# Retimed attention and FFN schedule, and a new split of the last down-projection and final normalisation

A Trainium2 kernel in Tile, reviewed for correctness before it was run.

## The reference

~~~python
import math
import jax, jax.numpy as jnp
from jax import lax
import numpy as np
D_MODEL = 1024
BATCH = 1
SEQ = 256
DEPTH = 2
HEAD_DIM = 64
D_MIX = D_MODEL
GROUP_W = D_MIX // 4
N_HEADS_A = GROUP_W // HEAD_DIM
N_HEADS_B = GROUP_W // HEAD_DIM
N_GROUPS_C = 4
N_GROUPS_D = 4
MOBA_BLOCK = 256
MOBA_TOPK = 3
QBLOCK = 128
ROPE_THETA = 500000.0
ROPE_DIM = HEAD_DIM // 4
SGU_CHUNK = 128
POOL_WINDOWS = (2, 4, 8, 16)
D_FF = 2816
CONV_WIDTH = 3
DN_ALPHA = (2 * DEPTH) ** 0.25
DN_BETA = (8 * DEPTH) ** -0.25
LN_EPS = 1e-5
IN_SIZES = (GROUP_W, GROUP_W, GROUP_W, GROUP_W, GROUP_W, GROUP_W, N_HEADS_B, GROUP_W, GROUP_W, GROUP_W)
IN_SPLITS = tuple(int(s) for s in np.cumsum(IN_SIZES)[:-1])
N_IN = int(sum(IN_SIZES))
kernel_name = "hybrid_moba_fox_sgu_pool_block"
def layer_norm(x, g, b):
    xf = x.astype(jnp.float32)
    mu = jnp.mean(xf, axis=-1, keepdims=True)
    var = jnp.mean(jnp.square(xf - mu), axis=-1, keepdims=True)
    return ((xf - mu) * lax.rsqrt(var + LN_EPS) * g.astype(jnp.float32) + b.astype(jnp.float32)).astype(x.dtype)
def to_heads(t, n_heads):
    b, s, _ = t.shape
    return t.reshape(b, s, n_heads, -1).transpose(0, 2, 1, 3)
def from_heads(t):
    b, h, s, d = t.shape
    return t.transpose(0, 2, 1, 3).reshape(b, s, h * d)
def rotary_tables(seq_len):
    pos = jnp.arange(seq_len, dtype=jnp.float32)
    inv_freq = ROPE_THETA ** (-jnp.arange(0, ROPE_DIM, 2, dtype=jnp.float32) / ROPE_DIM)
    ang = pos[:, None] * inv_freq[None, :]
    return jnp.cos(ang), jnp.sin(ang)
def partial_rotary(x, cos, sin):
    half = ROPE_DIM // 2
    cos = cos.astype(x.dtype)
    sin = sin.astype(x.dtype)
    x1 = x[..., :half]
    x2 = x[..., half:ROPE_DIM]
    return jnp.concatenate([x1 * cos - x2 * sin, x1 * sin + x2 * cos, x[..., ROPE_DIM:]], axis=-1)
def moba_attention(q, k, v):
    bsz, h, s, hd = q.shape
    s_pad = -(-s // MOBA_BLOCK) * MOBA_BLOCK
    pad = ((0, 0), (0, 0), (0, s_pad - s), (0, 0))
    q, k, v = jnp.pad(q, pad), jnp.pad(k, pad), jnp.pad(v, pad)
    nb = s_pad // MOBA_BLOCK
    n_sel = min(MOBA_TOPK, nb)
    scale = hd ** -0.5
    kb = k.reshape(bsz, h, nb, MOBA_BLOCK, hd)
    vb = v.reshape(bsz, h, nb, MOBA_BLOCK, hd)
    kbar = jnp.mean(kb.astype(jnp.float32), axis=3)
    gate = jnp.einsum('bhsd,bhnd->bhsn', q.astype(jnp.float32), kbar)
    q_blk = jnp.arange(s_pad) // MOBA_BLOCK
    fully_past = jnp.arange(nb)[None, :] < q_blk[:, None]
    gate = jnp.where(fully_past, gate, -jnp.inf)
    _, sel = lax.top_k(gate, n_sel)
    bi = jnp.arange(bsz)[:, None, None, None]
    hi = jnp.arange(h)[None, :, None, None]
    def one_chunk(n):
        start = n * QBLOCK
        blk = start // MOBA_BLOCK
        qc = lax.dynamic_slice_in_dim(q, start, QBLOCK, axis=2)
        selc = lax.dynamic_slice_in_dim(sel, start, QBLOCK, axis=2)
        valid = selc < blk
        ks = kb[bi, hi, selc]
        vs = vb[bi, hi, selc]
        s_sel = jnp.einsum('bhqd,bhqnjd->bhqnj', qc, ks).astype(jnp.float32) * scale
        s_sel = jnp.where(valid[..., None], s_sel, -jnp.inf).reshape(bsz, h, QBLOCK, n_sel * MOBA_BLOCK)
        k_own = lax.dynamic_slice_in_dim(k, blk * MOBA_BLOCK, MOBA_BLOCK, axis=2)
        v_own = lax.dynamic_slice_in_dim(v, blk * MOBA_BLOCK, MOBA_BLOCK, axis=2)
        s_own = jnp.einsum('bhqd,bhjd->bhqj', qc, k_own).astype(jnp.float32) * scale
        qpos = start + jnp.arange(QBLOCK)
        kpos = blk * MOBA_BLOCK + jnp.arange(MOBA_BLOCK)
        s_own = jnp.where(kpos[None, :] <= qpos[:, None], s_own, -jnp.inf)
        p = jax.nn.softmax(jnp.concatenate([s_sel, s_own], axis=-1), axis=-1)
        p_sel = p[..., :n_sel * MOBA_BLOCK].reshape(bsz, h, QBLOCK, n_sel, MOBA_BLOCK).astype(v.dtype)
        p_own = p[..., n_sel * MOBA_BLOCK:].astype(v.dtype)
        return (jnp.einsum('bhqnj,bhqnjd->bhqd', p_sel, vs)
                + jnp.einsum('bhqj,bhjd->bhqd', p_own, v_own))
    outs = lax.map(one_chunk, jnp.arange(s_pad // QBLOCK))
    out = outs.transpose(1, 2, 0, 3, 4).reshape(bsz, h, s_pad, hd)
    return out[:, :, :s]
def forgetting_attention(q, k, v, log_f):
    bsz, h, s, hd = q.shape
    scale = hd ** -0.5
    c = jnp.cumsum(log_f, axis=-1)
    kpos = jnp.arange(s)
    def one_block(n):
        start = n * QBLOCK
        qc = lax.dynamic_slice_in_dim(q, start, QBLOCK, axis=2)
        cq = lax.dynamic_slice_in_dim(c, start, QBLOCK, axis=2)
        logits = (jnp.einsum('bhqd,bhkd->bhqk', qc, k).astype(jnp.float32) * scale
                  + cq[..., :, None] - c[..., None, :])
        qpos = start + jnp.arange(QBLOCK)
        logits = jnp.where(kpos[None, :] <= qpos[:, None], logits, -jnp.inf)
        p = jax.nn.softmax(logits, axis=-1).astype(v.dtype)
        return jnp.einsum('bhqk,bhkd->bhqd', p, v)
    outs = lax.map(one_block, jnp.arange(s // QBLOCK))
    return outs.transpose(1, 2, 0, 3, 4).reshape(bsz, h, s, hd)
def causal_spatial_gating(u, v, ln_g, ln_b, w_s, b_s):
    bsz, s, width = v.shape
    g = N_GROUPS_C
    c = width // g
    vn = layer_norm(v.reshape(bsz, s, g, c), ln_g.reshape(g, c), ln_b.reshape(g, c))
    vc = vn.reshape(bsz, s // SGU_CHUNK, SGU_CHUNK, g, c)
    causal = jnp.tril(jnp.ones((SGU_CHUNK, SGU_CHUNK), dtype=bool))
    w = jnp.where(causal[None], w_s, jnp.zeros_like(w_s))
    mixed = jnp.einsum('gts,bnsgc->bntgc', w, vc) + b_s.T[None, None, :, :, None]
    return u * mixed.reshape(bsz, s, width)
def multiscale_pool(p, w_g, scale):
    bsz, s, width = p.shape
    g = len(POOL_WINDOWS)
    c = width // g
    pg = p.reshape(bsz, s, g, c).astype(jnp.float32)
    cs = jnp.concatenate([jnp.zeros((bsz, 1, g, c), jnp.float32), jnp.cumsum(pg, axis=1)], axis=1)
    t = jnp.arange(s)
    outs = []
    for gi, win in enumerate(POOL_WINDOWS):
        cs_g = cs[:, :, gi]
        lo = jnp.maximum(t + 1 - win, 0)
        window_sum = cs_g[:, 1:] - cs_g[:, lo]
        count = jnp.minimum(t + 1, win).astype(jnp.float32)
        outs.append(window_sum / count[None, :, None] - pg[:, :, gi])
    pooled = jnp.stack(outs, axis=2).astype(p.dtype)
    mixed = jnp.einsum('bsgc,gcd->bsgd', pooled, w_g)
    return mixed.reshape(bsz, s, width) * scale
def hybrid_mixer(x, w_in, b_forget, sgu_ln_g, sgu_ln_b, sgu_w, sgu_b, pool_w, pool_scale, w_o, cos, sin):
    z = x @ w_in
    aq, ak, av, bq, bk, bv, bf, cu, cv, dp = jnp.split(z, IN_SPLITS, axis=-1)
    ya = moba_attention(partial_rotary(to_heads(aq, N_HEADS_A), cos, sin),
                        partial_rotary(to_heads(ak, N_HEADS_A), cos, sin),
                        to_heads(av, N_HEADS_A))
    log_f = jax.nn.log_sigmoid((bf + b_forget).astype(jnp.float32)).transpose(0, 2, 1)
    yb = forgetting_attention(to_heads(bq, N_HEADS_B), to_heads(bk, N_HEADS_B),
                              to_heads(bv, N_HEADS_B), log_f)
    yc = causal_spatial_gating(jax.nn.gelu(cu, approximate=False), jax.nn.gelu(cv, approximate=False),
                               sgu_ln_g, sgu_ln_b, sgu_w, sgu_b)
    yd = multiscale_pool(dp, pool_w, pool_scale)
    y = jnp.concatenate([from_heads(ya), from_heads(yb), yc, yd], axis=-1)
    return y @ w_o
def conv_gated_ffn(x, w_up, conv_w, conv_b, w_down):
    h = x @ w_up
    h = lax.conv_general_dilated(h, conv_w[:, None, :], window_strides=(1,),
                                 padding=[(CONV_WIDTH - 1, 0)],
                                 dimension_numbers=('NWC', 'WIO', 'NWC'),
                                 feature_group_count=h.shape[-1]) + conv_b
    gate, val = jnp.split(h, 2, axis=-1)
    return (jax.nn.silu(gate) * val) @ w_down
def setup_inputs(seed: int = 0) -> dict:
    key = jax.random.key(seed)
    ks = jax.random.split(key, 20)
    L = DEPTH
    nrm = jax.random.normal
    f32 = jnp.float32
    ch = GROUP_W // N_GROUPS_D
    return {
        'x': nrm(ks[0], (BATCH, SEQ, D_MODEL), f32),
        'w_in': nrm(ks[1], (L, D_MODEL, N_IN), f32) * D_MODEL ** -0.5,
        'b_forget': 3.0 + 0.1 * nrm(ks[2], (L, N_HEADS_B), f32),
        'sgu_ln_g': 1.0 + 0.05 * nrm(ks[3], (L, GROUP_W), f32),
        'sgu_ln_b': 0.02 * nrm(ks[4], (L, GROUP_W), f32),
        'sgu_w': nrm(ks[5], (L, N_GROUPS_C, SGU_CHUNK, SGU_CHUNK), f32) * SGU_CHUNK ** -0.5,
        'sgu_b': 1.0 + 0.1 * nrm(ks[6], (L, N_GROUPS_C, SGU_CHUNK), f32),
        'pool_w': nrm(ks[7], (L, N_GROUPS_D, ch, ch), f32) * ch ** -0.5,
        'pool_scale': 1.0 + 0.1 * nrm(ks[8], (L, GROUP_W), f32),
        'w_o': nrm(ks[9], (L, D_MIX, D_MODEL), f32) * D_MIX ** -0.5 * DN_BETA,
        'ln1_g': 1.0 + 0.05 * nrm(ks[10], (L, D_MODEL), f32),
        'ln1_b': 0.02 * nrm(ks[11], (L, D_MODEL), f32),
        'w_up': nrm(ks[12], (L, D_MODEL, 2 * D_FF), f32) * D_MODEL ** -0.5,
        'conv_w': nrm(ks[13], (L, CONV_WIDTH, 2 * D_FF), f32) * CONV_WIDTH ** -0.5,
        'conv_b': 0.02 * nrm(ks[14], (L, 2 * D_FF), f32),
        'w_down': nrm(ks[15], (L, D_FF, D_MODEL), f32) * D_FF ** -0.5 * DN_BETA,
        'ln2_g': 1.0 + 0.05 * nrm(ks[16], (L, D_MODEL), f32),
        'ln2_b': 0.02 * nrm(ks[17], (L, D_MODEL), f32),
    }
def reference(x, w_in, b_forget, sgu_ln_g, sgu_ln_b, sgu_w, sgu_b, pool_w, pool_scale, w_o,
              ln1_g, ln1_b, w_up, conv_w, conv_b, w_down, ln2_g, ln2_b):
    cos, sin = rotary_tables(x.shape[1])
    for l in range(DEPTH):
        y = hybrid_mixer(x, w_in[l], b_forget[l], sgu_ln_g[l], sgu_ln_b[l], sgu_w[l], sgu_b[l],
                         pool_w[l], pool_scale[l], w_o[l], cos, sin)
        x = layer_norm(DN_ALPHA * x + y, ln1_g[l], ln1_b[l])
        y = conv_gated_ffn(x, w_up[l], conv_w[l], conv_b[l], w_down[l])
        x = layer_norm(DN_ALPHA * x + y, ln2_g[l], ln2_b[l])
    return x
_drawn_inputs = setup_inputs
def setup_inputs(seed=0):
    import zlib
    import numpy as np
    out = dict(_drawn_inputs(seed))
    spreads = {}
    factors = {'b_forget': 64.0,
     'sgu_ln_g': 8.0,
     'sgu_ln_b': 33.377,
     'sgu_b': 3.328,
     'pool_scale': 2.709,
     'conv_b': 6.606}
    for name, (base, spread) in spreads.items():
        noise = np.random.default_rng([zlib.crc32(name.encode()), seed]).standard_normal(out[name].shape)
        drawn = base * np.exp(spread * noise) if base else spread * noise
        out[name] = __import__('jax').numpy.asarray(drawn.astype(out[name].dtype))
    for name, factor in factors.items():
        out[name] = (out[name] * factor).astype(out[name].dtype)
    return out
~~~

## The kernel before

This version passed the check below.

~~~python
import math
from contextlib import ExitStack, nullcontext
import concourse.bass as bass
import concourse.tile as tile
from concourse import mybir
from concourse._compat import with_exitstack
F32 = mybir.dt.float32
F32R = mybir.dt.float32r
BF16 = mybir.dt.bfloat16
AF = mybir.ActivationFunctionType
ALU = mybir.AluOpType
P = 128
S = 256
DM = 1024
DEPTH = 2
NKT = DM // P
DFF = 2816
NPAIR = DFF // P
HD = 64
ALPHA = (2 * DEPTH) ** 0.25
LN_EPS = 1e-5
SCALE = HD ** -0.5
MASK = -(2.0**100)
RAWS = 5
LOWS = 10
HIGHS = 12
AHEAD = 6
URGENT = 400
NCALM = 1
CALM = 4
REACH_O = 6
REACH_D = 6
ORDERED = ("vector", "scalar")
NTOK = 2
WARM = 8
HALVES = ((0, 512), (512, 512))
THREE = ((0, 512), (512, 256), (768, 256))
SPANS = ((0, P), (P, 2 * P))
SKEW = ((9, 4), (9, 4))
WU = 1040
W2 = 4
YB = 8
Z_ORDER = (2, 1, 3, 4, 5, 0)
O_ORDER = (0, 2, 6, 7, 4, 5, 1, 3)
LEAD = 5
LATE = O_ORDER[4:]
TURN_O = (6,)
TURN_D = (6, 8)
DOWN_AFTER = {j: (j - 1,) for j in range(7, NPAIR - 2)}
DOWN_AFTER.update({4: (0, 1), 5: (2, 3), 6: (4, 5), NPAIR - 1: (NPAIR - 3, NPAIR - 2), NPAIR: (NPAIR - 1,)})
CW_COS, CW_SIN, CW_WIN, CW_ID, CW_TRI, CW_MASK = 0, 256, 512, 548, 676, 932
CW = 1188
@with_exitstack
def hybrid_block(ctx, tc, x, xT, wA1, wA3, wZ, wO, wU, wD, lnp, vecs, sguwT, sgub, scalep, convp, poolw, consts, out):
    nc = tc.nc
    ctx.enter_context(nc.allow_low_precision("float32r parts of an exact split"))
    cpool = ctx.enter_context(tc.tile_pool(name="cpool", bufs=1))
    wpool = ctx.enter_context(tc.tile_pool(name="wpool", bufs=2))
    apool = ctx.enter_context(tc.tile_pool(name="apool", bufs=2))
    ppool = ctx.enter_context(tc.tile_pool(name="ppool", bufs=8, space=bass.MemoryType.PSUM))
    def psum():
        return ppool.tile([P, 512], F32, tag="ps", name="ps")
    cst = cpool.tile([P, CW], F32, name="cst")
    cos = cst[:, CW_COS:CW_COS + 256]
    sin = cst[:, CW_SIN:CW_SIN + 256]
    ident = cst[:, CW_ID:CW_ID + P]
    start = cst[:, CW_WIN:CW_WIN + 32].rearrange("p (g t) -> p g t", g=2)
    wins, means = cst[:, CW_WIN + 32:CW_WIN + 34], cst[:, CW_WIN + 34:CW_WIN + 36]
    tri = cst[:, CW_TRI:CW_TRI + 256]
    mask = cst[:, CW_MASK:CW_MASK + 256]
    neghalf = cpool.tile([P, 8], F32, name="neghalf")
    stream = []
    index = {}
    def plan(key, src, width):
        index[key] = len(stream)
        stream.append((src, width))
    for l in range(DEPTH):
        for i in range(4):
            plan((l, "A1", i), wA1[l, i], 1024)
        for i in range(2):
            plan((l, "A3", i), wA3[l, i], 1040)
        for i in Z_ORDER:
            for c in range(2):
                plan((l, "Z", 2 * i + c), wZ[l, 2 * i + c], 1024)
        for kt in O_ORDER:
            plan((l, "O", kt), wO[l, kt], 1024)
        for j in range(NPAIR + 4):
            if j < NPAIR:
                for c in range(2):
                    plan((l, "U", j, c), wU[l, j, c], 1024)
            for kt in DOWN_AFTER.get(j, ()):
                plan((l, "D", kt), wD[l, kt], 1024)
    units = {}
    loaded = {}
    done = {"dma": 0, "split": 0}
    depth = [1]
    reach = [0]
    behind = [None]
    def fence():
        return tc.issue_after(behind[0].ins) if behind[0] is not None else nullcontext()
    def load_one(pieces=1):
        i = done["dma"]
        src, width = stream[i]
        raw = wpool.tile([P, WU], F32, tag="wr", name="wr", bufs=RAWS)
        n = width // pieces
        for p in range(pieces):
            nc.sync.dma_start(raw[:, p * n:(p + 1) * n], src[:, p * n:(p + 1) * n])
        loaded[i] = raw
        done["dma"] += 1
    def split_one(pieces=1):
        i = done["split"]
        width = stream[i][1]
        while done["dma"] <= i:
            load_one(pieces)
        raw = loaded.pop(i)
        h = wpool.tile([P, WU], F32R, tag="wh", name="wh", bufs=HIGHS)
        lo = wpool.tile([P, WU], F32R, tag="wl", name="wl", bufs=LOWS)
        n = width // pieces
        for p in range(pieces):
            ps = slice(p * n, (p + 1) * n)
            nc.scalar.copy(h[:, ps], raw[:, ps])
            with fence():
                nc.vector.tensor_sub(lo[:, ps], raw[:, ps], h[:, ps].bitcast(F32))
        units[i] = (h, lo)
        done["split"] += 1
        while done["dma"] < min(done["split"] + depth[0], len(stream)):
            load_one()
    def weights(key):
        i = index[key]
        ahead = reach[0]
        while done["split"] <= min(i + ahead, len(stream) - 1):
            split_one()
        return units[i]
    xTb = cpool.tile([P, NKT, 2, S], F32R, name="xT")
    xTh, xTl = xTb[:, :, 0, :], xTb[:, :, 1, :]
    x_sb = [None, None]
    def load_x():
        for m in range(2):
            x_sb[m] = apool.tile([P, DM], F32, tag=f"x{m}", name=f"x{m}", bufs=1)
            for n in range(2):
                nc.sync.dma_start(x_sb[m][:, 512 * n:512 * n + 512], x[m * P:(m + 1) * P, 512 * n:512 * n + 512])
    def load_xT(k0, kn):
        ks = slice(k0, k0 + kn)
        xt = apool.tile([P, 2, S], F32, tag="w2", name="xt", bufs=W2)
        xv = xt[:, :kn, :]
        nc.sync.dma_start(xv, xT[:, ks, :])
        return ks, xv
    def split_xT(ks, xv):
        nc.scalar.copy(xTh[:, ks, :], xv)
        nc.vector.tensor_sub(xTl[:, ks, :], xv, xTh[:, ks, :].bitcast(F32))
    idle = apool.tile([P, 512], F32, tag="w2", name="idle", bufs=W2).bitcast(BF16)[:, 0:512]
    nc.vector.memset(idle, 0.0)
    warm = psum()
    first = load_xT(0, 1)
    load_one(2)
    for i in range(WARM):
        nc.tensor.matmul(warm, idle[:, :P], idle, start=(i == 0), stop=(i == WARM - 1))
    second = load_xT(1, 1)
    split_xT(*first)
    split_one(2)
    split_xT(*second)
    for k0, kn in ((2, 2), (4, 2), (6, 2)):
        split_xT(*load_xT(k0, kn))
        split_one()
    nc.gpsimd.memset(neghalf, -0.5)
    weights((0, "A1", 3))
    reach[0] = LEAD
    depth[0] = RAWS
    def load_consts(o, e):
        nc.sync.dma_start(cst[:, o:e], consts[:, o:e])
    nlx = cpool.tile([P, 2, P], F32, name="nlx")
    nc.gpsimd.memset(nlx, 0.0)
    fq = [cpool.tile([P, S], F32, name=f"fq{h}") for h in range(2)]
    fk = [cpool.tile([P, S], F32, name=f"fk{h}") for h in range(2)]
    def pick_heads(i):
        for hh in range(2):
            o = HD - HD * hh
            for t, r, one in ((fq[hh], o, 1 / SCALE), (fk[hh], o + 32, -1 / SCALE)):
                nc.gpsimd.memset(t[r:r + 32, :], 0.0)
                nc.gpsimd.affine_select(out=t[r:r + 32, :], in_=t[r:r + 32, :], pattern=[[0, S]],
                                        compare_op=ALU.not_equal, fill=one, base=-(2 * i + hh), channel_multiplier=1)
    pick_heads(0)
    coef = cpool.tile([P, 8, 8], F32, name="coef")
    for i, c in enumerate((1 / 15, 1 / 13, 1 / 11, 1 / 9, 1 / 7, 1 / 5, 1 / 3, 1.0)):
        nc.gpsimd.memset(coef[:, i], c)
    def bcast_rows(src, n):
        return bass.AP(tensor=src.tensor, offset=src.offset, ap=[[0, P], [1, n]])
    lay = {}
    def load_layer(l):
        d = {}
        d["vec"] = apool.tile([P, 516], F32, tag="vec", name="vec", bufs=1)
        nc.sync.dma_start(d["vec"], bcast_rows(vecs[l], 516))
        d["scale"] = apool.tile([P, 2], F32, tag="scale", name="scale")
        nc.sync.dma_start(d["scale"], scalep[l])
        d["sb"] = apool.tile([P, 2, P], F32, tag="sb", name="sb", bufs=1)
        for g in range(2):
            row = sgub[l, g]
            nc.sync.dma_start(d["sb"][g * HD:(g + 1) * HD],
                              bass.AP(tensor=row.tensor, offset=row.offset, ap=[[0, HD], [P, 2], [1, P]]))
        d["sw"] = apool.tile([P, 4, P], F32, tag="sw", name="sw", bufs=1)
        nc.sync.dma_start(d["sw"], sguwT[l])
        nc.gpsimd.affine_select(out=d["sw"], in_=d["sw"], pattern=[[0, 4], [1, P]], compare_op=ALU.is_ge,
                                fill=0.0, base=0, channel_multiplier=-1)
        d["pw"] = apool.tile([P, 2, P], F32, tag="pw", name="pw", bufs=1)
        nc.sync.dma_start(d["pw"], poolw[l])
        lay[l] = d
    def load_conv(l):
        cv = apool.tile([P, 4, 2 * NPAIR], F32, tag="conv", name="conv", bufs=1)
        nc.sync.dma_start(cv, convp[l])
        lay[l]["conv"] = cv
    def load_ln(l, which):
        t = apool.tile([P, 2, DM], F32, tag="lnp", name="lnp", bufs=1)
        row = lnp[l, which]
        nc.sync.dma_start(t, bass.AP(tensor=row.tensor, offset=row.offset, ap=[[0, P], [DM, 2], [1, DM]]))
        return t
    recent = {"vector": None, "scalar": None}
    class Recorded:
        def __init__(self, name):
            self.name, self.engine = name, getattr(nc, name)
        def __getattr__(self, op):
            def call(*a, **k):
                ins = getattr(self.engine, op)(*a, **k)
                recent[self.name] = ins
                return ins
            return call
    vector, scalar = Recorded("vector"), Recorded("scalar")
    def urgent(f):
        def g(*a, **k):
            with ExitStack() as es:
                es.enter_context(tc.high_priority(offset=URGENT))
                for e in ORDERED:
                    if recent[e] is not None:
                        es.enter_context(tc.issue_after(recent[e].ins))
                return f(*a, **k)
        return g
    class Norm:
        def __init__(self, m, final):
            self.m, self.final, self.last = m, final, final and m == 1
            self.step = 256 if self.last else 512
            self.st = apool.tile([P, 4, 6], F32, tag="lnst", name="lnst")
            self.tv = {}
        @urgent
        def part(self, o, w, acc):
            r = x_sb[self.m]
            vector.scalar_tensor_tensor(r[:, o:o + w], r[:, o:o + w], ALPHA, acc[:, :w], op0=ALU.mult, op1=ALU.add)
            for c in range(o, o + w, self.step):
                vector.bn_stats(self.st[:, c // self.step, :], r[:, c:c + self.step])
        @urgent
        def finish(self, ln, between=None):
            r, m = x_sb[self.m], self.m
            mv = apool.tile([P, 4], F32, tag="mv", name="mv")
            vector.bn_aggr(mv[:, 0:2], self.st[:, :DM // self.step, :].rearrange("p a b -> p (a b)"))
            vector.tensor_scalar(mv[:, 2:3], mv[:, 1:2], LN_EPS, None, op0=ALU.add)
            nc.gpsimd.tensor_tensor(mv[:, 3:4], mv[:, 2:3], neghalf[:, 0:1], op=ALU.pow)
            if between is not None:
                between()
            vector.scalar_tensor_tensor(r, r, mv[:, 0:1], ln[:, 0, :], op0=ALU.subtract, op1=ALU.mult)
            for i, (o, w) in enumerate(((0, 640), (640, 384)) if self.last else HALVES):
                ns = slice(o, o + w)
                behind[0] = vector.scalar_tensor_tensor(r[:, ns], r[:, ns], mv[:, 3:4], ln[:, 1, ns],
                                                        op0=ALU.mult, op1=ALU.add)
                if self.final:
                    (nc.sync, nc.scalar)[i % 2].dma_start(out[m * P:(m + 1) * P, ns], r[:, ns])
        def where(self, n):
            return slice(4 * n, 4 * n + 4), slice(self.m * P, (self.m + 1) * P)
        @urgent
        def high(self, n):
            r = x_sb[self.m]
            tp = psum()
            for k in range(4):
                nc.tensor.transpose(tp[:, k * P:(k + 1) * P], r[:, 512 * n + k * P:512 * n + (k + 1) * P], ident)
            self.tv[n] = tp.rearrange("p (k t) -> p k t", k=4)
            ks, ms = self.where(n)
            scalar.copy(xTh[:, ks, ms], self.tv[n])
        @urgent
        def low(self, n):
            ks, ms = self.where(n)
            vector.tensor_sub(xTl[:, ks, ms], self.tv[n], xTh[:, ks, ms].bitcast(F32))
        def turn(self, n):
            self.high(n)
            self.low(n)
    def mixer(l, norm2):
        d = lay[l]
        vec = d["vec"]
        yT = {}
        def result(kt, src):
            yh = apool.tile([P, S], F32R, tag="yh", name="yh", bufs=YB)
            yl = apool.tile([P, S], F32R, tag="yl", name="yl", bufs=YB)
            scalar.copy(yh, src)
            vector.tensor_sub(yl, src, yh.bitcast(F32))
            yT[kt] = (yh, yl)
        V, VN = [], []
        zf = apool.tile([P, 2, 4], F32, tag="zf", name="zf")
        def tokens(key, ms, between=None):
            wd, nk = {"A1": (512, 2), "A3": (260, 4)}[key]
            accs = {m: psum() for m in ms}
            for k in range(NKT):
                h, lo = weights((l, key, k // nk))
                o = (k % nk) * wd
                wh, wl = h[:, o:o + wd], lo[:, o:o + wd]
                for m in ms:
                    a, t = accs[m][:, :wd], slice(m * P, (m + 1) * P)
                    nc.tensor.matmul(a, xTh[:, k, t], wh, start=(k == 0), stop=False)
                    nc.tensor.matmul(a, xTh[:, k, t], wl, start=False, stop=False)
                    if len(ms) > 1:
                        nc.tensor.matmul(a, xTl[:, k, t], wh, start=False, stop=(k == NKT - 1))
            if len(ms) == 1:
                if between is not None:
                    between()
                for k in range(NKT):
                    h = weights((l, key, k // nk))[0]
                    o = (k % nk) * wd
                    nc.tensor.matmul(a, xTl[:, k, t], h[:, o:o + wd], start=False, stop=(k == NKT - 1))
            return [accs[m] for m in ms]
        @urgent
        def value_results(accs):
            for acc in accs:
                v = apool.tile([P, 512], F32, tag="v", name="v")
                scalar.copy(v, acc)
                V.append(v)
        gating_norm = {}
        zz = zf.rearrange("p m h -> p (m h)")
        @urgent
        def gate_results(accs):
            small = [apool.tile([P, 8], F32, tag=f"fg{i}", name="fg") for i in range(8)]
            nz, w, t1, s1, s2, pl, low, nlog = small
            for m, acc in enumerate(accs):
                vector.tensor_add(zf[:, m, :], acc[:, 256:260], vec[:, 512:516])
            vector.scalar_tensor_tensor(nz, zz, -1.0, zz, op0=ALU.mult, op1=ALU.min)
            for acc in accs:
                gv = apool.tile([P, 4, HD], F32, tag="tk", name="gv")
                scalar.activation(gv.rearrange("p g c -> p (g c)"), acc[:, :256], AF.Gelu)
                VN.append(gv)
            scalar.activation(w, nz, AF.Exp)
            st = apool.tile([P, 8, 6], F32, tag="sst", name="sst", bufs=1)
            mv = apool.tile([P, 8, 2], F32, tag="smv", name="smv", bufs=1)
            rs = apool.tile([P, 8], F32, tag="srs", name="srs", bufs=1)
            for m, gv in enumerate(VN):
                for g in range(4):
                    vector.bn_stats(st[:, 4 * m + g, :], gv[:, g, :])
                for g in range(4):
                    vector.bn_aggr(mv[:, 4 * m + g, :], st[:, 4 * m + g, :])
            vector.tensor_scalar(rs, mv[:, :, 1], LN_EPS, None, op0=ALU.add)
            nc.gpsimd.tensor_tensor(rs, rs, neghalf, op=ALU.pow)
            vector.tensor_scalar(t1, w, 2.0, None, op0=ALU.add)
            vector.tensor_scalar(low, zz, 0.0, None, op0=ALU.min)
            vector.reciprocal(t1, t1)
            vector.tensor_mul(s1, w, t1)
            vector.tensor_mul(s2, s1, s1)
            gating_norm.update(mv=mv, rs=rs, s1=s1, s2=s2, pl=pl, low=low, nlog=nlog)
        @urgent
        def normalise(ms, second):
            mv, rs = gating_norm["mv"], gating_norm["rs"]
            for m in ms:
                for c in range(4):
                    g, i = VN[m][:, c, :], 4 * m + c
                    if second:
                        vector.scalar_tensor_tensor(g, g, rs[:, i:i + 1], vec[:, 256 + HD * c:256 + HD * (c + 1)],
                                                    op0=ALU.mult, op1=ALU.add)
                    else:
                        vector.scalar_tensor_tensor(g, g, mv[:, i, 0:1], vec[:, HD * c:HD * (c + 1)],
                                                    op0=ALU.subtract, op1=ALU.mult)
        def forget_gates(part):
            g, t = nc.gpsimd, gating_norm
            s1, s2, pl, nlog = t["s1"], t["s2"], t["pl"], t["nlog"]
            if part == 0:
                g.tensor_mul(pl, s2, coef[:, 0])
            for i in ((1, 2, 3), (4, 5, 6))[part]:
                g.tensor_add(pl, pl, coef[:, i])
                g.tensor_mul(pl, pl, s2)
            if part == 0:
                return
            g.tensor_add(pl, pl, coef[:, 7])
            g.tensor_mul(pl, pl, s1)
            g.tensor_add(pl, pl, pl)
            g.tensor_sub(nlog, pl, t["low"])
            nv = nlog.rearrange("p (m h) -> p m h", m=2)
            for m in range(2):
                g.tensor_copy(nlx[:, m, :].rearrange("p (b c) -> p b c", b=4)[:, :, 0:4],
                              nv[:, m:m + 1, :].to_broadcast([P, 4, 4]))
        if norm2 is None:
            value_results(tokens("A1", (0, 1)))
            load_consts(CW_COS, CW_WIN)
            accs = tokens("A3", (0, 1))
            load_consts(CW_WIN, CW_TRI)
            load_consts(CW_TRI, CW)
        else:
            ln2 = norm2()
            reach[0] = AHEAD
            held = tokens("A1", (0,)), tokens("A3", (0,), lambda: ln2.turn(0))
            ln2.turn(1)
            value_results(held[0])
            value_results(tokens("A1", (1,)))
            accs = held[1] + tokens("A3", (1,))
        ordered = tc.manual_schedule(engines={mybir.EngineType.DVE, mybir.EngineType.Activation,
                                              mybir.EngineType.Pool})
        ordered.__enter__()
        gate_results(accs)
        @urgent
        def cumulate():
            ps = psum()
            nc.tensor.matmul(ps[:, :S], nlx[:, 0, :], tri, start=True, stop=False)
            nc.tensor.matmul(ps[:, P:S], nlx[:, 1, :], tri[:, 0:P], start=False, stop=True)
            for hh in range(2):
                o = HD - HD * hh
                scalar.copy(fk[hh][o:o + 32, :], ps[o:o + 32, :S])
                scalar.copy(fq[hh][o + 32:o + HD, :], ps[o + 32:o + HD, :S])
        gate_u = {}
        @urgent
        def gating_in(z_i):
            u = gate_u[0] = apool.tile([P, 2, 2, P], F32, tag="w2", name="u", bufs=W2)
            scalar.activation(u.rearrange("p a m t -> p (a m t)"), zacc[z_i], AF.Gelu)
        @urgent
        def gating():
            gate_u[1] = []
            for a in range(2):
                ps = psum()
                for m in range(2):
                    for c in range(2):
                        g = 2 * a + c
                        nc.tensor.matmul(ps[c * HD:(c + 1) * HD, m * P:(m + 1) * P], VN[m][:, g, :],
                                         d["sw"][:, g, :], start=True, stop=True)
                y = apool.tile([P, 2, P], F32, tag="yc", name="yc")
                vector.tensor_tensor(y, ps[:, :S].rearrange("p (m t) -> p m t", m=2),
                                        d["sb"][:, a:a + 1, :].to_broadcast([P, 2, P]), op=ALU.add)
                gate_u[1].append(y)
        @urgent
        def gating_out():
            u = gate_u[0]
            for a, y in enumerate(gate_u[1]):
                vector.tensor_mul(y, y, u[:, a])
                result(4 + a, y.rearrange("p m t -> p (m t)"))
        zacc = {}
        def feature(i, c):
            if c == 0:
                zacc[i] = psum()
            h, lo = weights((l, "Z", 2 * i + c))
            a = zacc[i][:, c * S:(c + 1) * S]
            for k in range(NKT):
                wh, wl = h[:, k * P:(k + 1) * P], lo[:, k * P:(k + 1) * P]
                nc.tensor.matmul(a, wh, xTh[:, k, :], start=(k == 0), stop=False)
                nc.tensor.matmul(a, wh, xTl[:, k, :], start=False, stop=False)
                nc.tensor.matmul(a, wl, xTh[:, k, :], start=False, stop=(k == NKT - 1))
        att = {}
        @urgent
        def copied(i, z_i):
            z = apool.tile([P, 512], F32, tag="w2", name="zrot", bufs=W2)
            scalar.copy(z, zacc[z_i])
            att[0, i] = {"z": z}
        @urgent
        def rotary(i, z_i):
            acc = zacc[z_i]
            z = att[0, i]["z"]
            qk = apool.tile([P, 2, S], F32, tag="w2", name="qk", bufs=W2)
            vector.tensor_mul(qk, acc.rearrange("p (a t) -> p a t", a=2), cos[:, None, :].to_broadcast([P, 2, S]))
            sw = apool.tile([P, 512], F32, tag="w2", name="swp", bufs=W2)
            vector.stream_shuffle(sw, z, [(q + 8) % 16 if q < 16 else q for q in range(32)])
            sw = sw.rearrange("p (a t) -> p a t", a=2)
            nc.gpsimd.tensor_mul(sw, sw, sin[:, None, :].to_broadcast([P, 2, S]))
            att[0, i] = {"qk": qk, "sw": sw}
        @urgent
        def rotated(i):
            t = att[0, i]
            vector.tensor_add(t["qk"], t["qk"], t["sw"])
        @urgent
        def forget(i, z_i):
            acc = zacc[z_i]
            for hh in range(2):
                rows = slice(hh * HD, (hh + 1) * HD)
                scalar.copy(fq[hh][rows, :], acc[rows, :S])
                scalar.copy(fk[hh][rows, :], acc[rows, S:])
            att[1, i] = {}
        @urgent
        def scores(mx, i):
            t = att[mx, i]
            nm = apool.tile([P, 2, 2], F32, tag="nm", name="nm")
            sm = t["sm"] = apool.tile([P, 2, 2], F32, tag="sm", name="sm")
            t["pr"] = [apool.tile([P, 384], F32, tag="pr", name="pr", bufs=4) for hh in range(2)]
            for hh, pr in enumerate(t["pr"]):
                if mx == 0:
                    rows = slice(hh * HD, (hh + 1) * HD)
                    q, k = t["qk"][rows, 0, :], t["qk"][rows, 1, :]
                else:
                    q, k = fq[hh], fk[hh]
                ps = psum()
                for m, (o, n) in enumerate(SPANS):
                    nc.tensor.matmul(ps[:, o:o + n], q[:, m * P:(m + 1) * P], k[:, 0:n], start=True, stop=True)
                for m, (o, n) in enumerate(SPANS):
                    vector.tensor_tensor_reduce(out=pr[:, o:o + n], in0=ps[:, o:o + n], in1=mask[:, 2 * P - n:],
                                                   op0=ALU.add, op1=ALU.min, scale=-SCALE, scalar=3e38,
                                                   accum_out=nm[:, hh, m:m + 1])
                for m, (o, n) in enumerate(SPANS):
                    scalar.activation(pr[:, o:o + n], pr[:, o:o + n], AF.Exp, bias=nm[:, hh, m:m + 1],
                                         scale=-1.0, accum_out=sm[:, hh, m:m + 1])
        @urgent
        def weighted(mx, i):
            t = att[mx, i]
            sm = t["sm"]
            for hh, pr in enumerate(t["pr"]):
                vector.reciprocal(sm[:, hh, :], sm[:, hh, :])
                for m, (o, n) in enumerate(SPANS):
                    vector.tensor_scalar(pr[:, o:o + n], pr[:, o:o + n], sm[:, hh, m:m + 1], None, op0=ALU.mult)
        @urgent
        def turned(mx, i):
            t = att[mx, i]
            t["pt"] = []
            for hh in range(2):
                tp = psum()
                for b in range(3):
                    nc.tensor.transpose(tp[:, b * P:(b + 1) * P], t["pr"][hh][:, b * P:(b + 1) * P], ident)
                pt = apool.tile([P, 384], F32, tag="pt", name="pt")
                scalar.copy(pt, tp[:, :384])
                t["pt"].append(pt)
        @urgent
        def values(mx, i):
            t = att[mx, i]
            yps = psum()
            for b, (o, n) in enumerate(((0, S), (P, P))):
                for hh in range(2):
                    vs = slice(256 * mx + HD * (2 * i + hh), 256 * mx + HD * (2 * i + hh + 1))
                    nc.tensor.matmul(yps[hh * HD:(hh + 1) * HD, o:o + n], V[b][:, vs],
                                     t["pt"][hh][:, b * S:b * S + n], start=(b == 0), stop=(b == 1))
            result(2 * mx + i, yps[:, :S])
        pool = {}
        @urgent
        def pooling(z_i):
            acc = zacc[z_i]
            W = 16 + S
            pp = apool.tile([P, 2, W], F32, tag="pp", name="pp", bufs=1)
            nc.gpsimd.memset(pp[:, :, 0:16], 0.0)
            scalar.copy(pp[:, :, 16:], acc.rearrange("p (a t) -> p a t", a=2))
            po = pool["po"] = apool.tile([P, 2, S], F32, tag="po", name="po", bufs=1)
            for g in range(2):
                scalar.mul(po[:, g, :], acc[:, g * S:(g + 1) * S], wins[:, g:g + 1])
            qq = apool.tile([P, 2, W], F32, tag="qq", name="qq", bufs=1)
            a2, a4, a8, a16 = qq, pp, qq[:, 1, :], pp[:, 1, :]
            nc.gpsimd.tensor_add(a2[:, :, 1:], pp[:, :, 1:], pp[:, :, :W - 1])
            nc.gpsimd.tensor_add(a4[:, :, 3:], a2[:, :, 3:], a2[:, :, 1:W - 2])
            nc.gpsimd.tensor_add(a8[:, 7:], a4[:, 1, 7:], a4[:, 1, 3:W - 4])
            nc.gpsimd.tensor_add(a16[:, 16:], a8[:, 16:], a8[:, 8:W - 8])
            pool["sums"] = a2[:, 0, :], a4[:, 0, :], a8, a16
        @urgent
        def pool_means():
            po = pool["po"]
            nc.gpsimd.tensor_mul(d["scale"], d["scale"], means)
            for i, total in enumerate(pool["sums"]):
                rows, g = slice(i % 2 * HD, (i % 2 + 1) * HD), i // 2
                nc.gpsimd.tensor_mul(total[rows, 16:32], total[rows, 16:32], start[rows, g, :])
                nc.gpsimd.tensor_sub(po[rows, g, :], total[rows, 16:], po[rows, g, :])
        @urgent
        def pool_out():
            ps = psum()
            for g in range(2):
                nc.tensor.matmul(ps[:, g * S:(g + 1) * S], d["pw"][:, g, :], pool["po"][:, g, :], start=True, stop=True)
            for g in range(2):
                yd = apool.tile([P, S], F32, tag="yc", name="yd")
                scalar.mul(yd, ps[:, g * S:(g + 1) * S], d["scale"][:, g:g + 1])
                result(6 + g, yd)
        oacc = {}
        def project(kt, ms, ns=(0, 1)):
            h, lo = weights((l, "O", kt))
            yh, yl = yT[kt]
            first, last = kt == O_ORDER[0], kt == O_ORDER[-1]
            for m in ms:
                t = slice(m * P, (m + 1) * P)
                for n in ns:
                    if (m, n) not in oacc:
                        oacc[m, n] = psum()
                    c = slice(512 * n, 512 * n + 512)
                    nc.tensor.matmul(oacc[m, n], yh[:, t], h[:, c], start=first, stop=False)
                    nc.tensor.matmul(oacc[m, n], yh[:, t], lo[:, c], start=False, stop=False)
                    nc.tensor.matmul(oacc[m, n], yl[:, t], h[:, c], start=False, stop=last)
        both = (0, 1)
        def lead(n):
            reach[0] = max(reach[0], n)
        feature(2, 0)
        forget_gates(0)
        feature(2, 1)
        copied(0, 2)
        rotary(0, 2)
        feature(1, 0)
        forget_gates(1)
        rotated(0)
        normalise(both, False)
        feature(1, 1)
        pooling(1)
        feature(3, 0)
        if norm2 is None:
            load_x()
        scores(0, 0)
        feature(3, 1)
        weighted(0, 0)
        forget(0, 3)
        normalise(both, True)
        pool_means()
        lead(LEAD + 1)
        feature(4, 0)
        cumulate()
        feature(4, 1)
        copied(1, 4)
        turned(0, 0)
        scores(1, 0)
        rotary(1, 4)
        values(0, 0)
        pick_heads(1)
        weighted(1, 0)
        feature(5, 0)
        rotated(1)
        pool_out()
        feature(5, 1)
        turned(1, 0)
        forget(1, 5)
        scores(0, 1)
        feature(0, 0)
        weighted(0, 1)
        values(1, 0)
        lead(LEAD + 2)
        feature(0, 1)
        turned(0, 1)
        scores(1, 1)
        gating()
        weighted(1, 1)
        lead(LEAD + 3)
        project(0, both)
        values(0, 1)
        gating_in(0)
        lead(LEAD + 4)
        project(2, both)
        turned(1, 1)
        gating_out()
        if l + 1 < DEPTH:
            pick_heads(0)
        lead(LEAD + 5)
        project(6, both)
        values(1, 1)
        project(7, both)
        ordered.__exit__(None, None, None)
        reach[0] = 0
        norms = [Norm(m, False) for m in both]
        load_conv(l)
        ln = load_ln(l, 0)
        for n in range(2):
            for kt in LATE:
                project(kt, (0,), (n,))
            norms[0].part(512 * n, 512, oacc[0, n])
        norms[0].finish(ln)
        reach[0] = REACH_O
        step = 0
        for n in range(2):
            for kt in LATE:
                project(kt, (1,), (n,))
                step += 1
                if step == len(LATE):
                    norms[1].part(0, 512, oacc[1, 0])
                if step == TURN_O[0]:
                    norms[0].turn(0)
        norms[0].high(1)
        def rest():
            norms[1].part(512, 512, oacc[1, 1])
            norms[1].finish(ln, lambda: norms[0].low(1))
            return norms[1]
        return rest
    def ffn(l, norm1):
        cv = lay[l]["conv"]
        skew, fill = SKEW[l]
        cut = HALVES if l + 1 < DEPTH else THREE
        acc = {}
        pss, toks, gs = {}, {}, {}
        def up_tokens(j, m):
            ps = psum()
            ms = slice(m * P, (m + 1) * P)
            for k in range(NKT):
                h, lo = weights((l, "U", j, k // 4))
                wh, wl = h[:, (k % 4) * S:(k % 4 + 1) * S], lo[:, (k % 4) * S:(k % 4 + 1) * S]
                a = ps[:, :S]
                nc.tensor.matmul(a, xTh[:, k, ms], wh, start=(k == 0), stop=False)
                nc.tensor.matmul(a, xTh[:, k, ms], wl, start=False, stop=False)
            return ps
        def up_tokens_rest(j, m, ps):
            ms, a = slice(m * P, (m + 1) * P), ps[:, :S]
            for k in range(NKT):
                h = weights((l, "U", j, k // 4))[0]
                nc.tensor.matmul(a, xTl[:, k, ms], h[:, (k % 4) * S:(k % 4 + 1) * S], start=False, stop=(k == NKT - 1))
            t = apool.tile([P, S], F32, tag="tk", name="tk")
            scalar.copy(t, ps[:, :S])
            toks[j, m] = t
        @urgent
        def turn(j, m):
            if m == 0:
                pss[j] = psum()
            for c in range(2):
                o = c * S + m * P
                nc.tensor.transpose(pss[j][:, o:o + P], toks[j, m][:, c * P:(c + 1) * P], ident)
        def up(j):
            z = pss[j] = apool.tile([P, 2 * S], F32, tag="w2", name="zup", bufs=W2)
            for c in range(2):
                h, lo = weights((l, "U", j, c))
                ps = psum()
                for k in range(NKT):
                    wh, wl = h[:, k * P:(k + 1) * P], lo[:, k * P:(k + 1) * P]
                    nc.tensor.matmul(ps, wh, xTb[:, k].rearrange("p a t -> p (a t)"), start=(k == 0), stop=False)
                    nc.tensor.matmul(ps[:, :S], wl, xTh[:, k, :], start=False, stop=(k == NKT - 1))
                joined(z[:, c * S:(c + 1) * S], ps)
        @urgent
        def joined(z, ps):
            scalar.copy(z, ps[:, S:])
            vector.tensor_add(z, z, ps[:, :S])
        @urgent
        def gate(j):
            ps = pss[j]
            t = apool.tile([P, 2, S], F32, tag="v", name="cva")
            for c in range(2):
                ch = j + c * NPAIR
                a = t[:, c, :]
                z = ps[:, c * S:(c + 1) * S]
                scalar.activation(a, z, AF.Identity, bias=cv[:, 3, ch:ch + 1], scale=cv[:, 2, ch:ch + 1])
                vector.scalar_tensor_tensor(a[:, 1:], z[:, :S - 1], cv[:, 1, ch:ch + 1], a[:, 1:],
                                               op0=ALU.mult, op1=ALU.add)
                vector.scalar_tensor_tensor(a[:, 2:], z[:, :S - 2], cv[:, 0, ch:ch + 1], a[:, 2:],
                                               op0=ALU.mult, op1=ALU.add)
            gate_t, val = t[:, 0, :], t[:, 1, :]
            scalar.activation(gate_t, gate_t, AF.Silu)
            vector.tensor_mul(val, gate_t, val)
            gh = apool.tile([P, S], F32R, tag="yh", name="gh", bufs=YB)
            gl = apool.tile([P, S], F32R, tag="yl", name="gl", bufs=YB)
            scalar.copy(gh, val)
            vector.tensor_sub(gl, val, gh.bitcast(F32))
            gs[j] = gh, gl
        def down(j, m, spans=None):
            h, lo = weights((l, "D", j))
            t = slice(m * P, (m + 1) * P)
            gh, gl = gs[j]
            for o, w in spans or HALVES:
                if (m, o) not in acc:
                    acc[m, o] = psum() if o % 512 == 0 else acc[m, o - 256][:, 256:]
                a, c = acc[m, o][:, :w], slice(o, o + w)
                nc.tensor.matmul(a, gh[:, t], h[:, c], start=(j == 0), stop=False)
                nc.tensor.matmul(a, gh[:, t], lo[:, c], start=False, stop=False)
                nc.tensor.matmul(a, gl[:, t], h[:, c], start=False, stop=(j == NPAIR - 1 and o + w in (512, DM)))
        ln1 = norm1()
        reach[0] = AHEAD
        ln = load_ln(l, 1)
        begun = [up_tokens(j, 0) for j in range(NTOK)]
        for j in range(NTOK):
            up_tokens_rest(j, 0, begun[j])
            ln1.turn(j)
            turn(j, 0)
        begun = [up_tokens(j, 1) for j in range(NTOK)]
        for j in range(NTOK):
            up_tokens_rest(j, 1, begun[j])
            if j > 0:
                turn(j - 1, 1)
                gate(j - 1)
        for j in range(NTOK, NPAIR):
            up(j)
            if j == NTOK:
                turn(NTOK - 1, 1)
                gate(NTOK - 1)
            gate(j)
            if j == NPAIR - 1:
                behind[0] = recent["vector"]
            if j >= NPAIR - NCALM:
                reach[0] = CALM
            for kt in DOWN_AFTER.get(j, ()):
                if kt < NPAIR - 2:
                    down(kt, 0)
                if kt < NPAIR - skew:
                    down(kt, 1)
        if l + 1 < DEPTH:
            load_layer(l + 1)
        late = list(range(NPAIR - skew, NPAIR))
        for kt in late[:fill]:
            down(kt, 1)
        final = l == DEPTH - 1
        norms = [Norm(m, final) for m in range(2)]
        for n in range(2):
            for kt in (NPAIR - 2, NPAIR - 1):
                down(kt, 0, ((512 * n, 512),))
            norms[0].part(512 * n, 512, acc[0, 512 * n])
        norms[0].finish(ln)
        reach[0] = REACH_D
        step = 0
        for span in cut:
            for kt in late[fill:]:
                down(kt, 1, (span,))
                step += 1
                if not final and step == TURN_D[0]:
                    norms[0].turn(0)
                if not final and step == TURN_D[1]:
                    norms[0].high(1)
            if span == cut[0]:
                norms[1].part(*span, acc[1, span[0]])
        def rest():
            for o, w in cut[1:]:
                norms[1].part(o, w, acc[1, o])
            norms[1].finish(ln, None if final else lambda: norms[0].low(1))
            return norms[1]
        return rest
    load_layer(0)
    norm2 = None
    for l in range(DEPTH):
        norm1 = mixer(l, norm2)
        norm2 = ffn(l, norm1)
    norm2()
def _constants(np):
    c = np.zeros((P, CW), np.float32)
    pos = np.arange(S, dtype=np.float64)
    half = HD // 8
    freq = 500000.0 ** (-np.arange(0, 2 * half, 2, dtype=np.float64) / (2 * half))
    ang = (pos[None, :].astype(np.float32) * freq[:, None].astype(np.float32)).astype(np.float64)
    cos, sin = np.ones((HD, S)), np.zeros((HD, S))
    cos[:half] = cos[half:2 * half] = np.cos(ang)
    sin[:half], sin[half:2 * half] = -np.sin(ang), np.sin(ang)
    for h in range(2):
        rows = slice(h * HD, (h + 1) * HD)
        c[rows, CW_COS:CW_COS + S], c[rows, CW_SIN:CW_SIN + S] = cos, sin
    c[:, CW_ID:CW_ID + P] = np.eye(P)
    i = np.arange(P)
    c[:, CW_TRI:CW_TRI + P] = i[:, None] <= i[None, :]
    c[:, CW_TRI + P:CW_TRI + 2 * P] = 1.0
    c[:, CW_MASK + P:CW_MASK + 2 * P] = np.where(i[None, :] <= i[:, None], 0.0, MASK)
    for g, win in enumerate((2, 4, 8, 16)):
        o = CW_WIN + (g // 2) * 16
        rows = slice((g % 2) * HD, (g % 2 + 1) * HD)
        c[rows, o:o + 16] = win / np.minimum(np.arange(16) + 1, win)
        c[rows, CW_WIN + 32 + g // 2], c[rows, CW_WIN + 34 + g // 2] = win, 1.0 / win
    return c
def _layout(np, a):
    L = DEPTH
    f = {k: np.asarray(v) for k, v in a.items()}
    w = f["w_in"].reshape(L, NKT, P, -1).transpose(0, 2, 1, 3)
    aq, ak, av, bq, bk, bv, bf, cu, cv, dp = np.split(w, list(np.cumsum([256] * 6 + [4] + [256] * 2)), axis=3)
    c = np.ascontiguousarray
    g1 = np.concatenate([av, bv], 3).reshape(L, P, 4, 2 * 512).transpose(0, 2, 1, 3)
    up = f["w_up"].reshape(L, NKT, P, 2, NPAIR, P)
    wU = up.transpose(0, 4, 3, 2, 1, 5).reshape(L, NPAIR, 2, P, -1).copy()
    tok = up[:, :, :, :, :NTOK].reshape(L, 2, 4, P, 2, NTOK, P)
    wU[:, :NTOK] = tok.transpose(0, 5, 1, 3, 2, 4, 6).reshape(L, NTOK, 2, P, -1)
    d = {
        "x": f["x"].reshape(S, DM),
        "xT": f["x"].reshape(S, NKT, P).transpose(2, 1, 0),
        "wA1": g1,
        "wA3": np.concatenate([cv, bf], 3).reshape(L, P, 2, 4 * 260).transpose(0, 2, 1, 3),
        "wZ": np.stack([t[..., i * P:(i + 1) * P].reshape(L, P, -1) for t, i in (
            (cu, 0), (cu, 1), (dp, 0), (dp, 1), (aq, 0), (ak, 0), (bq, 0), (bk, 0), (aq, 1), (ak, 1), (bq, 1), (bk, 1))], 1),
        "wO": f["w_o"].reshape(L, NKT, P, DM),
        "wU": wU,
        "wD": f["w_down"].reshape(L, NPAIR, P, DM),
        "lnp": np.stack([f["ln1_g"], f["ln1_b"], f["ln2_g"], f["ln2_b"]], 1).reshape(L, 2, 2, DM),
        "vecs": np.concatenate([f["sgu_ln_g"], f["sgu_ln_b"], f["b_forget"]], 1),
        "sguwT": f["sgu_w"].transpose(0, 3, 1, 2),
        "sgub": f["sgu_b"].reshape(L, 2, 2, P).transpose(0, 2, 1, 3).reshape(L, 2, 2 * P),
        "scalep": f["pool_scale"].reshape(L, 2, P).transpose(0, 2, 1),
        "convp": np.concatenate([f["conv_w"], f["conv_b"][:, None]], 1).reshape(L, 4, 2 * NPAIR, P).transpose(0, 3, 1, 2),
    }
    pw = np.zeros((L, P, 2, P), np.float32)
    for g in range(4):
        r = slice((g % 2) * HD, (g % 2 + 1) * HD)
        pw[:, r, g // 2, r] = f["pool_w"][:, g]
    d["poolw"] = pw
    d["consts"] = _constants(np)
    return {k: c(v) for k, v in d.items()}
def kernel(**inputs):
    import numpy as _np
    import concourse.bacc as _bacc
    import concourse.tile as _tile
    from concourse.bass_utils import run_bass_kernel_spmd as _run
    nc = _bacc.Bacc("TRN2", target_bir_lowering=False, num_devices=1)
    arrays, args = {}, []
    for name, a in _layout(_np, inputs).items():
        arrays[f"in_{name}_dram"] = a
        args.append(nc.dram_tensor(f"in_{name}_dram", a.shape, F32, kind="ExternalInput").ap())
    args.append(nc.dram_tensor("out_0_dram", (S, DM), F32, kind="ExternalOutput").ap())
    with _tile.TileContext(nc) as tc:
        with tc.manual_schedule(engines={mybir.EngineType.PE}):
            hybrid_block(tc, *args)
    r = _run(nc, [arrays], core_ids=[0])
    return r.results[0]["out_0_dram"].reshape(1, S, DM)
~~~

## The change

The change shortens PE waits and the kernel's tail. Attention steps, the first FFN gate and the transposes after each norm move to places where their inputs should already be ready. In the last layer, the final 256 columns of token half 1 finish in a PSUM bank of their own, so VectorE can fold in the older bank while PE works on the last span. The closing scale and bias is shared among VectorE, ScalarE and GpSimd and leaves in three DMAs.

~~~diff
--- before.py
+++ after.py
@@ -35,18 +35,18 @@
 WARM = 8
 HALVES = ((0, 512), (512, 512))
 THREE = ((0, 512), (512, 256), (768, 256))
 SPANS = ((0, P), (P, 2 * P))
-SKEW = ((9, 4), (9, 4))
+SKEW = ((9, 4), (9, 3))
 WU = 1040
 W2 = 4
 YB = 8
 Z_ORDER = (2, 1, 3, 4, 5, 0)
 O_ORDER = (0, 2, 6, 7, 4, 5, 1, 3)
 LEAD = 5
 LATE = O_ORDER[4:]
-TURN_O = (6,)
-TURN_D = (6, 8)
+TURN_O = (7,)
+TURN_D = (7, 9)
 DOWN_AFTER = {j: (j - 1,) for j in range(7, NPAIR - 2)}
 DOWN_AFTER.update({4: (0, 1), 5: (2, 3), 6: (4, 5), NPAIR - 1: (NPAIR - 3, NPAIR - 2), NPAIR: (NPAIR - 1,)})
 CW_COS, CW_SIN, CW_WIN, CW_ID, CW_TRI, CW_MASK = 0, 256, 512, 548, 676, 932
 CW = 1188
@@ -239,12 +239,16 @@
             self.step = 256 if self.last else 512
             self.st = apool.tile([P, 4, 6], F32, tag="lnst", name="lnst")
             self.tv = {}
         @urgent
-        def part(self, o, w, acc):
+        def part(self, o, w, acc, complete=None, more=False):
+            r = x_sb[self.m][:, o:o + w]
+            if more:
+                vector.tensor_add(r, r, acc[:, :w])
+            else:
+                vector.scalar_tensor_tensor(r, r, ALPHA, acc[:, :w], op0=ALU.mult, op1=ALU.add)
             r = x_sb[self.m]
-            vector.scalar_tensor_tensor(r[:, o:o + w], r[:, o:o + w], ALPHA, acc[:, :w], op0=ALU.mult, op1=ALU.add)
-            for c in range(o, o + w, self.step):
+            for c in range(o, o + (w if complete is None else complete), self.step):
                 vector.bn_stats(self.st[:, c // self.step, :], r[:, c:c + self.step])
         @urgent
         def finish(self, ln, between=None):
             r, m = x_sb[self.m], self.m
@@ -254,14 +258,21 @@
             nc.gpsimd.tensor_tensor(mv[:, 3:4], mv[:, 2:3], neghalf[:, 0:1], op=ALU.pow)
             if between is not None:
                 between()
             vector.scalar_tensor_tensor(r, r, mv[:, 0:1], ln[:, 0, :], op0=ALU.subtract, op1=ALU.mult)
-            for i, (o, w) in enumerate(((0, 640), (640, 384)) if self.last else HALVES):
+            if self.last:
+                ns = slice(896, DM)
+                scalar.mul(r[:, ns], r[:, ns], mv[:, 3:4])
+                nc.gpsimd.tensor_add(r[:, ns], r[:, ns], ln[:, 1, ns])
+            for i, (o, w) in enumerate(((0, 448), (448, 448)) if self.last else HALVES):
                 ns = slice(o, o + w)
                 behind[0] = vector.scalar_tensor_tensor(r[:, ns], r[:, ns], mv[:, 3:4], ln[:, 1, ns],
                                                         op0=ALU.mult, op1=ALU.add)
                 if self.final:
                     (nc.sync, nc.scalar)[i % 2].dma_start(out[m * P:(m + 1) * P, ns], r[:, ns])
+            if self.last:
+                ns = slice(896, DM)
+                nc.sync.dma_start(out[m * P:(m + 1) * P, ns], r[:, ns])
         def where(self, n):
             return slice(4 * n, 4 * n + 4), slice(self.m * P, (self.m + 1) * P)
         @urgent
         def high(self, n):
@@ -600,33 +611,33 @@
         copied(1, 4)
         turned(0, 0)
         scores(1, 0)
         rotary(1, 4)
-        values(0, 0)
         pick_heads(1)
         weighted(1, 0)
         feature(5, 0)
+        values(0, 0)
         rotated(1)
         pool_out()
         feature(5, 1)
+        forget(1, 5)
         turned(1, 0)
-        forget(1, 5)
+        feature(0, 0)
         scores(0, 1)
-        feature(0, 0)
-        weighted(0, 1)
         values(1, 0)
         lead(LEAD + 2)
         feature(0, 1)
-        turned(0, 1)
+        weighted(0, 1)
         scores(1, 1)
         gating()
         weighted(1, 1)
         lead(LEAD + 3)
         project(0, both)
-        values(0, 1)
+        turned(0, 1)
         gating_in(0)
         lead(LEAD + 4)
         project(2, both)
+        values(0, 1)
         turned(1, 1)
         gating_out()
         if l + 1 < DEPTH:
             pick_heads(0)
@@ -690,9 +701,9 @@
                 pss[j] = psum()
             for c in range(2):
                 o = c * S + m * P
                 nc.tensor.transpose(pss[j][:, o:o + P], toks[j, m][:, c * P:(c + 1) * P], ident)
-        def up(j):
+        def up(j, between=None):
             z = pss[j] = apool.tile([P, 2 * S], F32, tag="w2", name="zup", bufs=W2)
             for c in range(2):
                 h, lo = weights((l, "U", j, c))
                 ps = psum()
@@ -700,8 +711,10 @@
                     wh, wl = h[:, k * P:(k + 1) * P], lo[:, k * P:(k + 1) * P]
                     nc.tensor.matmul(ps, wh, xTb[:, k].rearrange("p a t -> p (a t)"), start=(k == 0), stop=False)
                     nc.tensor.matmul(ps[:, :S], wl, xTh[:, k, :], start=False, stop=(k == NKT - 1))
                 joined(z[:, c * S:(c + 1) * S], ps)
+                if between is not None and c == 0:
+                    between()
         @urgent
         def joined(z, ps):
             scalar.copy(z, ps[:, S:])
             vector.tensor_add(z, z, ps[:, :S])
@@ -730,14 +743,15 @@
             h, lo = weights((l, "D", j))
             t = slice(m * P, (m + 1) * P)
             gh, gl = gs[j]
             for o, w in spans or HALVES:
-                if (m, o) not in acc:
-                    acc[m, o] = psum() if o % 512 == 0 else acc[m, o - 256][:, 256:]
+                first = (m, o) not in acc
+                if first:
+                    acc[m, o] = psum()
                 a, c = acc[m, o][:, :w], slice(o, o + w)
-                nc.tensor.matmul(a, gh[:, t], h[:, c], start=(j == 0), stop=False)
+                nc.tensor.matmul(a, gh[:, t], h[:, c], start=first, stop=False)
                 nc.tensor.matmul(a, gh[:, t], lo[:, c], start=False, stop=False)
-                nc.tensor.matmul(a, gl[:, t], h[:, c], start=False, stop=(j == NPAIR - 1 and o + w in (512, DM)))
+                nc.tensor.matmul(a, gl[:, t], h[:, c], start=False, stop=(j == NPAIR - 1))
         ln1 = norm1()
         reach[0] = AHEAD
         ln = load_ln(l, 1)
         begun = [up_tokens(j, 0) for j in range(NTOK)]
@@ -747,13 +761,14 @@
             turn(j, 0)
         begun = [up_tokens(j, 1) for j in range(NTOK)]
         for j in range(NTOK):
             up_tokens_rest(j, 1, begun[j])
-            if j > 0:
-                turn(j - 1, 1)
-                gate(j - 1)
+        def turn_first():
+            for j in range(NTOK - 1):
+                turn(j, 1)
+                gate(j)
         for j in range(NTOK, NPAIR):
-            up(j)
+            up(j, turn_first if j == NTOK else None)
             if j == NTOK:
                 turn(NTOK - 1, 1)
                 gate(NTOK - 1)
             gate(j)
@@ -787,13 +802,16 @@
                 if not final and step == TURN_D[0]:
                     norms[0].turn(0)
                 if not final and step == TURN_D[1]:
                     norms[0].high(1)
-            if span == cut[0]:
-                norms[1].part(*span, acc[1, span[0]])
+            o, w = span
+            if o == 0:
+                norms[1].part(o, w, acc[1, o])
+            elif o + w < DM:
+                norms[1].part(o, 512, acc[1, o], complete=w)
         def rest():
-            for o, w in cut[1:]:
-                norms[1].part(o, w, acc[1, o])
+            o, w = cut[-1]
+            norms[1].part(o, w, acc[1, o], more=len(cut) > 2)
             norms[1].finish(ln, None if final else lambda: norms[0].low(1))
             return norms[1]
         return rest
     load_layer(0)
~~~

## The check

The check is the build for the chip, then a run in the instruction-level simulator with its race detector on. The run must end, and the outputs must be finite and agree with the reference within bounds. The ways it can end:

A. it passes
B. a data race: two accesses to the same memory (SBUF, PSUM or DRAM) that nothing orders, a PSUM bank conflict among them
C. a semaphore race: a wait that different increments can meet, or an increment or clear that is not ordered with a wait and can change what the wait sees
D. deadlock or hang: instructions wait on each other for ever, whether the build finds the cycle, the simulator stops, or the run times out
E. NaN or inf turns up in an output or on the way
F. wrong values: finite, but they differ from the reference by more than the check allows
G. a read of memory that was never written or still holds another tile's data, or an access out of bounds
H. the build refuses the kernel: no space, an operand or instruction that the hardware rules do not allow, or a check of the builder such as low-precision accumulation
I. the chip stops the program with an error

## The review, before the run

**Split accumulator, the riskiest place.** In layer 1, `SKEW` (9,3) gives `late` = 13..21. `down(kt, 1)` runs full width for kt 0..15, and 16..21 run span by span.
- Columns 768..1023 of kt 0..15 lie in `acc[1,512][:, 256:]`. Kt 16..21 go to a fresh `acc[1,768] = psum()`, opened by `start=first`.
- `part(512, 512, acc[1,512], complete=256)` adds the first portion with ALPHA. `part(768, 256, ..., more=True)` adds the second without ALPHA. Each term is counted once.
- Statistics chunks are 0 and 256, then 512, then 768. All four `st` rows are written before `bn_aggr` reads them.
- In `acc[1,512]`, the stop falls on a matmul covering columns 0..255 only, while 0..511 are read. `cumulate` and `up` already read columns whose last matmul had no stop, so this is not a new pattern.
- The new start clears only its own bank's bits, as the Trainium skill's PSUM page states. Five accumulators at most fit the eight banks.

With `HALVES`, `start=first` equals the old `j == 0`, because kt 0 comes first for both token halves. `rest()` then does an ordinary `part(512, 512)`.

**Weight and gate slots at the end.** `YB` is 8 and gs[13..21] is nine tiles, so gate(21) waits for `down(13, 1)`. That is still the first late matmul and does not need gs[21]. D13..D21 need nine of the ten low slots. Nothing follows them in the stream, so keeping D16 longer blocks nobody.

**Mixer order.** PE, DVE, ACT and Pool follow program order here, so slot counts decide.
- `pt` (2): each `turned` is followed by its `values` before the next `turned`, with (0,1) after `project(0)` and (1,1) after `values(0,1)`.
- `pr` (4): at `scores(1,1)`, the (0,1) and (1,1) pairs are live. (1,0) was released by `turned(1,0)`.
- `sm` and `nm` (2): `weighted(0,1)` still precedes `scores(1,1)`.
- PSUM peaks at `turned(0,1)`: zacc[0], four `oacc`, two transposes, seven of eight.
- `yc`: `pool_out` releases its two tiles before `gating` takes two. `yh`/`yl`: the eight results keep their order.
- `fq`/`fk`: `forget(1, 5)` and `pick_heads(1)` come after `scores(1,0)` and before `scores(1,1)`.
- Every `project(kt)` follows the result it reads: 0, 2, 6 and 7 are ready in time, and 4, 5, 1 and 3 come before the `LATE` loops.
- At reach 10, the lo tile of unit O0+12 waits for `project(6)` itself. That PE work needs only earlier vector results, as before.

**FFN start.** `turn_first` runs after column half 0 of `up(2)`. `tk` holds toks[0,1] and toks[1,1], exactly two, as before. pss[0], pss[1] and the `up` banks stay below eight. Gate order 0, 1, 2 is kept.

**Turn steps.** `TURN_O` 7 is within 8 steps. `TURN_D` 7 and 9 are within the 10 steps of layer 0 (five kts, two spans), so both turns fire before `low(1)`. The final layer skips them.

**Final norm.** The slices 0..447, 448..895 and 896..1023 tile the row. `scalar.mul` with `mv[:, 3:4]` and then the GpSimd add of `ln[:, 1, ns]` compute the same affine result. Tile orders the chain from the full-width subtract to mul, add and DMA, and the VectorE slices are disjoint from it. Both operands of the GpSimd add are in SBUF. A column operand to `scalar.mul` is already used in `pooling`.

**Numerics.** One extra fp32 addition on 256 columns is negligible.

Least trust: the partial-column stop and the two-part sum around `acc[1,768]`. The arithmetic closes there.

Chances: A 92%, B 1%, C 0.5%, D 3%, E 0.5%, F 1.5%, G 0.5%, H 1%, I 0%.

Forecast: A.

## The result

The version passed the check. It also gave the right result on a Trainium2 chip.

## Which parts matter

Each of these was run through the same check:

- the change without its part at lines 39 to 48 (from `SKEW = ((9, 4), (9, 4))`) of the kernel before: passed the check
- the change without its part at lines 734 to 795 (from `if (m, o) not in acc:`) of the kernel before: passed the check

## Why

The change passed the check and gave the right result on a Trainium2 chip. The places below are in order of risk.

**The accumulator of columns 768 to 1023.** In layer 1, `SKEW` (9, 3) makes `late` 13..21. Token half 1 is accumulated at full width for kt 0..15, then kt 16..21 go span by span.
- The key (1, 768) first appears at kt 16. `acc[1,768] = psum()` therefore takes a new bank, and `start=first` opens it.
- With the old `start=(j == 0)`, that first matmul would have had no start. By the Trainium skill's PSUM page, it would then add to old contents wherever the written-bit was still set.
- The older portion, kt 0..15, stays in the upper half of `acc[1,512]`.
- `norms[1].part(o, 512, acc[1, o], complete=w)` adds that portion with ALPHA. The later `part(..., more=len(cut) > 2)` uses `vector.tensor_add`. Without the `more` branch, ALPHA would multiply the residual twice.
- The statistics chunk at column 768 is written by the second `part`, ahead of `bn_aggr`.
- In layer 0, `cut` has two spans, so `more` is false and the path is the old one.

**Weights and gate tiles at the end.** D13..D21 are nine pairs against `LOWS = 10`. Gate tiles 13..21 are nine against `YB = 8`.
- The waiter, `gate(21)`, stands earlier in the code. The holder of its slot, `down(13, 1)`, stands later.
- PE gets from one to the other without gate 21: its work there is `down(19, 0)` and then `down(13, 1)`, which read `gs[19]` and `gs[13]`. The wait ends.
- `fill` still begins at 13, so the smaller fill does not change this.

**Mixer order.** Here `tc.manual_schedule` fixes DVE, ACT and Pool, and the outer one fixes PE. For the attention tiles, each slot's last reader stands before the write that reuses it.
- `pt` has two slots, and every `turned` is followed by its `values` before the next `turned`.
- `pr` has four. At `scores(1, 1)` the (0,1) pair is still live, and `turned(1, 0)` has freed the pair of (1,0).
- `values(0, 1)` now follows `project(2, both)`, yet yT[1] is first read in the `LATE` loops.

**Turns.** Layer 0 runs five kts over two spans, ten steps, so 7 and 9 both fire. A value of 11 in the second place would have left `self.tv[1]` unset for `norms[0].low(1)`.

**Closing scale.** Columns 0..447, 448..895 and 896..1023 cover the row, each with its own DMA. The last slice goes from `scalar.mul` to the GpSimd add to the DMA on the same tile, so Tile orders it.

**What the runs settle.** The kernel with the old `SKEW`, `TURN_O` and `TURN_D` passed. So did the kernel with the old `down`, the old place of the first gate and the old closing parts. Neither piece is needed for a right result, and each of these two kernels passed the check.

The second run restored the old start rule together with the shared bank, so the slip of keeping only the old start was not run. The other slips named above were not run either. The new mixer order and the closing scale were present in all three runs, so they are shown to work but not isolated.

## On a chip

A simulator pass alone leaves open how real PSUM bits meet the freshly opened bank; the PSUM page of the Trainium skill says a matmul with the first flag clears them for its bank and quadrants. The code sets that flag through `start=first`, and the reported chip run gave the right result. Whether the new order is faster is shown by nothing here.

## The review in hindsight

The forecast was right. The deciding step was the trace of `acc[1,768]`: kt 0..15 in the upper half of one bank, kt 16..21 in a new one opened by `start=first`, and each portion added once because of `more`. That turned the most suspicious edit into a sum that could be checked.

The slot counts for `pt`, `pr`, `yh`/`yl` and the weight tiles answered the deadlock question for those tags.

One gap is real. The review never counts tag "w2" in the mixer, although `scores(0, 1)` moved behind `feature(0, 0)` and so holds the second `qk` tile longer. The count closes: the first `qk` is last read in `scores(0, 0)`. After that come `zrot`, `qk` and the shuffled tile, at most three of `W2 = 4`. `scores(0, 1)` has released `qk` before `gating_in(0)` takes one for `u`.

## What to carry to other kernels

When the tail of an accumulation moves to a bank of its own, check three things together: that its first matmul opens the bank, that the older portion is still added, and that a scale on the residual is applied only once. On trn2 a matmul without the first flag adds wherever the written-bit is set, and wrong sums raise no error.

When instructions move in a schedule with fixed engine order, list for each tag the last reader of every slot and see that it can run before the write that reuses the slot is needed. Step numbers that trigger work inside a loop must be compared with the loop's real count of steps.
